# A change to a kernel

A Trainium2 kernel in Tile. Each change is traced through the code before it is run; then its result is given, and at the end why.

## The inputs

From the reference program:

~~~python
D_MODEL = 1024
BATCH = 1
SEQ = 256
DEPTH = 1
D_MIX = D_MODEL
D_S5 = D_MIX // 2
S5_GROUP = 16
N_S5_GROUPS = D_S5 // S5_GROUP
S5_STATE = 64
D_GDN = D_MIX - D_S5
GDN_HEAD_DIM = 128
N_GDN_HEADS = D_GDN // GDN_HEAD_DIM
CONV_WIDTH = 4
CHUNK = 64
D_IN = D_S5 + 4 * D_GDN + 2 * N_GDN_HEADS
N_EXPERT_GROUPS = 4
EXPERTS_PER_GROUP = 8
N_EXPERTS = N_EXPERT_GROUPS * EXPERTS_PER_GROUP
TOP_K_IN_GROUP = 2
D_EXPERT = D_MODEL // 4
N_MOD = 6
EPS = 1e-6
DEPTH_2 = 4
N_MIXERS = 3
N_A = (DEPTH_2 + 2) // 3
N_B = (DEPTH_2 + 1) // 3
N_C = DEPTH_2 // 3
D_FF = 2816
NEG_INF = -1e30
HEADS_A = 16
HEAD_DIM_A = D_MODEL // HEADS_A
LEFT_CHUNKS = 8
BAND = (LEFT_CHUNKS + 1) * CHUNK
REL_CLIP = 128
GMLP_CHUNK = 128
D_GATE = D_MODEL
GMLP_GROUPS = 8
GMLP_GROUP_DIM = D_GATE // GMLP_GROUPS
HEADS_C = 8
HEAD_DIM_C = D_MODEL // (2 * HEADS_C)
Q_BLOCK = 128
_drawn_inputs = setup_inputs
def setup_inputs(seed=0):
    out = dict(first_inputs(seed))
    for name, value in second_inputs(seed + 1).items():
        if name != "x":
            out[name + "_2"] = value
    return out
def setup_inputs(seed=0):
    import zlib
    import numpy as np
    out = dict(_drawn_inputs(seed))
    spreads = {}
    factors = {'norm1_g': 3.311,
     'lam_re': 64.0,
     's5_b_re': 4.045,
     's5_b_im': 2.887,
     's5_c_re': 3.217,
     's5_c_im': 3.653,
     'b_glu': 41.285,
     'gdn_norm_g': 3.7,
     'b_ln_g_2': 3.595,
     'b_ln_b_2': 3.162,
     'c_lambda_2': 2.888,
     'norm2_g': 5.974}
    for name, (base, spread) in spreads.items():
        noise = np.random.default_rng([zlib.crc32(name.encode()), seed]).standard_normal(out[name].shape)
        drawn = base * np.exp(spread * noise) if base else spread * noise
        out[name] = jnp.asarray(drawn.astype(out[name].dtype))
    for name, factor in factors.items():
        out[name] = (out[name] * factor).astype(out[name].dtype)
    return out
~~~

## The kernel

This version passes the check below. Parts that the changes do not touch are left out, as marked.

~~~python
import math
from contextlib import ExitStack
import concourse.bass as bass
import concourse.tile as tile
from concourse import mybir
F32 = mybir.dt.float32
F32R = mybir.dt.float32r
I32 = mybir.dt.int32
AF = mybir.ActivationFunctionType
OP = mybir.AluOpType
PSUM = bass.MemoryType.PSUM
DRAM = bass.MemoryType.DRAM
P = 128
D = 1024
KD = D // P
S = 256
NT = 2
EPS = 1e-6
D_FF = 2816
KF = D_FF // P
def view(ap, offset, dims):
    return bass.AP(tensor=ap.tensor, offset=ap.offset + offset, ap=[list(d) for d in dims])
class Net:
    def __init__(self, nc, tc, ctx):
# ... lines 25 to 32 stand in the diff
        nc.gpsimd.affine_select(out=ident, in_=ident, compare_op=OP.is_equal, fill=0.0, base=0,
                                pattern=[[-1, P]], channel_multiplier=1)
        self.ident = ident
# ... lines 36 to 40 left out
        self.mhalf = self.tile_k([P, 16], "mhalf")
        nc.gpsimd.memset(self.mhalf, -0.5)
    def tile_k(self, shape, name, dt=F32):
        return self.keep.tile(shape, dt, name=name)
    def stage(self, pool, raw, hi, lo):
        self.wp, self.nraw, self.nhi, self.nlo = pool, raw, hi, lo
    def unit(self, src, a):
        nc = self.nc
        raw = self.wp.tile([P, a, 2048 // a], F32, name="raw", bufs=self.nraw)
# ... lines 50 to 69 left out
    def mm3a(self, out, w, kk, cols, x, k, start, stop):
        nc = self.nc
        (xh, xl), (wh, wl) = x, w
        nc.tensor.matmul(out, wh[:, kk, cols], xh[:, k], start=start, stop=False)
        nc.tensor.matmul(out, wh[:, kk, cols], xl[:, k], start=False, stop=False)
        nc.tensor.matmul(out, wl[:, kk, cols], xh[:, k], start=False, stop=stop)
# ... lines 76 to 82 left out
    def split_T(self, hi, lo, k0, t, src, n, gain=None):
        nc = self.nc
        ts = slice(t * P, (t + 1) * P)
        p = self.pt.tile([P, n, P], F32, name="ptr")
        for j in range(n):
            nc.tensor.transpose(p[:, j], src[:, j * P:(j + 1) * P], self.ident)
        if gain is None:
            nc.scalar.activation(hi[:, k0:k0 + n, ts], p, AF.Copy)
            nc.vector.tensor_sub(lo[:, k0:k0 + n, ts], p, hi[:, k0:k0 + n, ts].bitcast(F32))
            return
        for j in range(n):
            g = gain[:, k0 + j:k0 + j + 1]
            nc.scalar.activation(hi[:, k0 + j, ts], p[:, j], AF.Copy, scale=g)
            nc.vector.scalar_tensor_tensor(lo[:, k0 + j, ts], p[:, j], g, hi[:, k0 + j, ts].bitcast(F32),
                                           op0=OP.mult, op1=OP.subtract)
class Blocks(Net):
    def pre(self, t, g, apply_r=False):
        nc, x = self.nc, self.x[t]
        ss = self.sm.tile([P, 1], F32, name="ss")
        nc.scalar.activation(self.junk, x, AF.Square, accum_out=ss)
        r = self.rstd(ss, D)
        if t == 0:
            self.xT = (self.actp.tile([P, KD, S], F32R, name="xTh"), self.actp.tile([P, KD, S], F32R, name="xTl"))
            self.r = {}
        self.r[t] = r
        src = x
# ... lines 109 to 116 left out
        ss = self.sm.tile([P, 2], F32, name="ss2")
# ... lines 118 to 128 left out
    def gain_cols_prep(self, ng):
        nc = self.nc
        self.gains = self.tile_k([P, 2, 96], "gains")
        for h in range(2):
            rows = self.keep.tile([96, P], F32, name="grows", bufs=1)
            nc.gpsimd.dma_start(rows, ng[2 * h:2 * h + 2].rearrange("l s (k n) -> (l s k) n", n=P))
            p = self.pt.tile([P, 96], F32, name="ptr")
            nc.tensor.transpose(p, rows, self.ident[0:96, 0:96])
            nc.vector.tensor_copy(self.gains[:, h], p)
# ... lines 138 to 140 left out
    def gain_rows(self, src, n=D, name="grow", bufs=2):
# ... lines 142 to 147 left out
    def chunk_B(self, us, t):
        p = self.ps.tile([P, 512], F32, name="acc")
        for k in range(KD):
            self.mm3(p, self.xT, k, t, us[k // 4], k % 4, slice(0, 512), k == 0, k == KD - 1)
        return p
    def chunk_A(self, us, j):
        p = self.ps.tile([P, 2, S], F32, name="acc")
        for i in range(2):
            c = slice((2 * j + i) * P, (2 * j + i + 1) * P)
            for k in range(KD):
                self.mm3a(p[:, i], us[k // 4], k % 4, c, self.xT, k, k == 0, k == KD - 1)
        return p
# ... lines 160 to 168 left out
    def out_proj(self, hT, nk, w, finish, tail=3):
        acc = [[self.ps.tile([P, 512], F32, name="acc") for n in range(2)] for t in range(NT)]
# ... lines 171 to 179 left out
        tail = min(tail, nu)
# ... lines 181 to 189 left out
    def big(self, i, shape, dt=F32):
        return self.actp.tile(shape, dt, name=f"b{i}")
# ... lines 192 to 198 left out
            p = self.pt.tile([P, 2, NT, P], F32, name="ptr")
# ... lines 200 to 222 left out
        s = self.ps.tile([P, 512], F32, name="acc")
# ... lines 224 to 239 left out
        tp = self.pt.tile([P, 384], F32, name="ptr")
# ... lines 241 to 270 left out
        qk = {}
# ... lines 272 to 281 left out
            o = self.work.tile([P, 2, S], F32, name="kT" if j else "qT", tag="t2", bufs=4)
# ... lines 283 to 299 left out
                o = self.ps.tile([P, S], F32, name="acc")
# ... lines 301 to 331 left out
            p = self.pt.tile([P, 4, P], F32, name="ptr")
# ... lines 333 to 355 left out
                p = self.ps.tile([P, 4, P], F32, name="acc")
# ... lines 357 to 365 left out
        N = 2 * D
# ... lines 367 to 400 left out
        qk, ob = {}, {}
# ... lines 402 to 404 left out
            o = self.work.tile([P, 2, S], F32, name="kT" if j else "qT", tag="t2", bufs=4)
# ... lines 406 to 412 left out
            o = [self.ps.tile([P, 2, P], F32, name="acc") for t in range(NT)]
# ... lines 414 to 440 left out
    def second_block(self, ins, done):
        I = ins
        nc = self.nc
        rbd = [self.rel_bias_prep(I["a_rel_bias_2"][j], j) for j in range(2)]
        ng = I["norm_g_2"]
# ... lines 446 to 477 left out
HALF = P
NPAIR = 16
class First(Blocks):
    def g2k(self, name, dt=F32, shape=(P, 4, P)):
        return self.f.tile(list(shape), dt, name=name, tag="g", bufs=self.ng)
# ... lines 483 to 485 left out
        p = self.pt.tile([P, n], F32, name="ptr")
# ... lines 487 to 505 left out
        self.ml = [m[:, 4 + l] for l in range(6)]
# ... lines 507 to 513 left out
        self.ones2 = f.tile([P, 2], F32, name="ones2")
# ... lines 515 to 517 left out
    def ada_rows(self, w, b, n0, lhs):
        nc = self.nc
        m = lhs(0).shape[1]
        p = self.ps.tile([m, 512], F32, name="acc")
        for h in range(2):
            raw = self.wp.tile([P, 4, 512], F32, name="raw", bufs=self.nraw)
            nc.sync.dma_start(raw, view(w, h * 512 * 6 * D + n0, [[6 * D, P], [P * 6 * D, 4], [1, 512]]))
# ... lines 525 to 539 stand in the diff
        return t
# ... lines 541 to 547 stand in the diff
        cb = [self.g2k("cb") for _ in range(2)]
        for h in range(2):
            nc.vector.tensor_copy(cb[h], self.cact[:, 4 * h:4 * h + 4].unsqueeze(2).to_broadcast([P, 4, P]))
        self.xT = (self.f.tile([P, KD, S], F32R, name="xTh"), self.f.tile([P, KD, S], F32R, name="xTl"))
        rs = []
        for t in range(NT):
            ss = self.sm.tile([P, 1], F32, name="ss")
            nc.scalar.activation(self.junk, self.x[t], AF.Square, accum_out=ss)
            rs.append(self.rstd(ss, D))
# ... lines 557 to 563 stand in the diff
            p, sh = self.ada_rows(I["w_ada"], I["b_ada"], c0, lambda k: cb[k // 4][:, k % 4])
            nc.vector.tensor_add(sh, sh, p)
            for t in range(NT):
                a = self.g2k("ain", F32, (P, 512))
                nc.vector.scalar_tensor_tensor(a, self.x[t][:, c0:c0 + 512], rs[t], gr, op0=OP.mult, op1=OP.mult)
                nc.vector.tensor_add(a, a, sh)
                self.split_T(*self.xT, 4 * h, t, a, 4)
    def s5_consts(self, I):
# ... lines 572 to 585 stand in the diff
        lr, li, step, th, a, rho, k, c, s, br, bi, fr, fi, t1, t2, den = [v[:, i] for i in range(16)]
        for i, dst in enumerate((lr, li, step)):
            self.rows_T(dst, lp[:, i])
        V, ec = nc.vector, self.ec
# ... lines 590 to 595 left out
        V.tensor_scalar(k, k, magic, None, op0=OP.add)
# ... lines 597 to 628 left out
        T = (f.tile([P, NPAIR, HALF], F32, name="tc"), f.tile([P, NPAIR, HALF], F32, name="ts"))
        nc.gpsimd.memset(T[0][:, :, 0:1], 1.0)
        nc.gpsimd.memset(T[1][:, :, 0:1], 0.0)
        n = 1
# ... lines 633 to 639 stand in the diff
            V.tensor_mul(tt, src[1], sb)
            V.tensor_sub(dst[0], dst[0], tt)
            V.tensor_mul(dst[1], src[0], sb)
# ... lines 643 to 652 left out
            V.tensor_scalar(w[:, 1, :, i], s, 2.0 * i - 1.0, None, op0=OP.mult)
# ... lines 654 to 660 stand in the diff
            nc.gpsimd.memset(bc[i], 0.0)
            for h in range(2):
                r = slice(h * 64, h * 64 + 64)
# ... lines 664 to 670 left out
        for i in range(2):
            p = self.pt.tile([P, 4, P], F32, name="ptr")
# ... lines 673 to 704 stand in the diff
                m = self.f.tile([P, 4, P], F32, name="s5m", bufs=2)
                n = self.f.tile([P, 4, P], F32, name="s5n", bufs=2)
                V.tensor_mul(m, p, cb)
# ... lines 708 to 710 left out
                rb = self.rho[:, j:j + 1].to_broadcast([P, P])
                for i in range(2):
                    V.tensor_tensor_scan(n[:, 2 * i], rb, m[:, 2 * i], 0.0, op0=OP.mult, op1=OP.add)
                cr = self.sm.tile([P, 2, 2], F32, name="carry")
                z = n[:, 0:3:2, P - 1]
                G = nc.gpsimd
# ... lines 717 to 728 stand in the diff
            for i in range(2):
                c = slice((2 * j + i) * P, (2 * j + i + 1) * P)
                for k in range(4):
                    self.mm3a(p[:, i], us, k, c, (yh, yl), k, k == 0, k == 3)
            for i in range(2):
                q = 2 * j + i
                s = self.g2k("sig", F32, (P, S))
                nc.scalar.activation(s, p[:, i], AF.Sigmoid, bias=self.pk[:, 52 + q:53 + q])
# ... lines 737 to 752 stand in the diff
        nc.vector.tensor_copy(ab, p8)
        p = self.pt.tile([P, NT, 8], F32, name="ptr")
        for t in range(NT):
            nc.tensor.transpose(p[:, t], ab[:, t * P:(t + 1) * P], self.ident[0:8, 0:8])
# ... lines 757 to 764 stand in the diff
        for t in range(NT):
            V.tensor_add(x[:, :, t], p[:, t, 0:4].rearrange("p (a c) -> p a c", a=2), dtb[:, :, t])
            V.tensor_copy(beta[:, :, t], p[:, t, 4:8].rearrange("p (a c) -> p a c", a=2))
        x, beta, al, ax, g, gc, tail, egc, tmp = map(fl, (x, beta, al, ax, g, gc, tail, egc, tmp))
# ... lines 769 to 771 left out
        V.scalar_tensor_tensor(ax, x, 0.0, ax, op0=OP.max, op1=OP.add)
        V.scalar_tensor_tensor(g, ax, -1.0, al, op0=OP.mult, op1=OP.mult)
        nc.scalar.activation(beta, beta, AF.Sigmoid)
        pg = self.pt.tile([P, 2, 8], F32, name="ptr")
# ... lines 776 to 782 left out
    def conv(self, p, i0, name):
        nc = self.nc
        a = self.g2k(name, F32, (P, 2, S))
        for h in range(2):
            w = [self.pk[:, 12 * j + i0 + h:12 * j + i0 + h + 1] for j in range(4)]
            nc.scalar.activation(a[:, h], p[:, h], AF.Copy, scale=w[3])
            for d in range(1, 4):
                nc.vector.scalar_tensor_tensor(a[:, h, d:], p[:, h, 0:S - d], w[3 - d], a[:, h, d:],
                                               op0=OP.mult, op1=OP.add)
        nc.scalar.activation(a, a, AF.Silu)
        return a
    def gdn_pair(self, hp, qT, kT, vT, sz):
# ... lines 795 to 812 stand in the diff
            A.activation(o, p, AF.Copy)
            return o
        def prod(lhs, rhs):
            p = bank()
            for i in range(4):
                T.matmul(p[:, i], lhs(i), rhs(i), start=True, stop=True)
            return p
        pk = head_T(kT)
        ssk = sm.tile([P, 4], F32, name="ssk")
        for i in range(4):
            A.activation(self.junk[:, 0:P], pk[:, i], AF.Square, accum_out=ssk[:, i:i + 1])
# ... lines 824 to 835 stand in the diff
            V.scalar_tensor_tensor(et[:, i], p[:, i], col["gc"][:, i:i + 1], self.mneg, op0=OP.subtract, op1=OP.add)
        A.activation(et, et, AF.Exp)
# ... lines 838 to 966 stand in the diff
    def moe_rows(self, I):
        nc = self.nc
        self.mrow = []
        for h in range(2):
            c0 = h * 512
            gr = self.g2k("g2r", F32, (P, 512))
# ... lines 973 to 981 left out
        ss = self.sm.tile([P, 1], F32, name="ss")
        nc.scalar.activation(self.junk, x, AF.Square, accum_out=ss)
# ... lines 984 to 992 left out
            p = self.pt.tile([P, 4, P], F32, name="ptr")
# ... lines 994 to 1002 left out
        nc.vector.tensor_tensor(o, v, m.to_broadcast([P, NT, n]), op=OP.is_equal)
# ... lines 1004 to 1006 left out
        nc.vector.tensor_tensor(o, o, w.to_broadcast([P, NT, n]), op=OP.is_equal)
        return m, o
    def moe_consts(self, I):
# ... lines 1010 to 1014 left out
        nc.gpsimd.iota(self.desc, pattern=[[-1, 8]], base=16, channel_multiplier=0,
                       allow_small_or_imprecise_dtypes=True)
# ... lines 1017 to 1023 stand in the diff
        self.before, self.ones = tri[:, 0], tri[:, 1]
    def route(self):
        nc, sm, V, A = self.nc, self.sm, self.nc.vector, self.nc.scalar
        X = mybir.AxisListType.X
        p = self.ps.tile([36, S], F32, name="acc")
# ... lines 1029 to 1032 left out
        p = self.pt.tile([P, NT, 36], F32, name="ptr")
# ... lines 1034 to 1038 left out
        m, og = self.first_max(gl, 4, self.desc[:, 0:4], "og")
# ... lines 1040 to 1042 left out
        pg = sm.tile([P, NT, 1], F32, name="pg", bufs=1)
        V.tensor_reduce(pg, e, axis=X, op=OP.add)
# ... lines 1045 to 1049 left out
        sel = sm.tile([P, NT, 8], F32, name="sel", bufs=1)
# ... lines 1051 to 1059 left out
        V.tensor_scalar(w1, w2, 1.0, None, op0=OP.add)
# ... lines 1061 to 1063 left out
        cw = sm.tile([P, NT, 8], F32, name="cw", bufs=1)
# ... lines 1065 to 1067 left out
        p = self.pt.tile([P, 3, 4], F32, name="ptr")
# ... lines 1069 to 1075 left out
        rk = sm.tile([P, NT], F32, name="rk1", bufs=1)
        V.tensor_reduce(rk, rank, axis=X, op=OP.add)
        cnt = sm.tile([P, 4], F32, name="cnt", bufs=1)
        V.tensor_copy(cnt, p[:, 2])
        self.og, self.cw, self.rk, self.cnt = og, cw, rk, cnt
        return self.gather([(g, 0.0) for g in range(NG)], "")
# ... lines 1082 to 1094 stand in the diff
            x = []
# ... lines 1096 to 1102 stand in the diff
                else:
# ... lines 1104 to 1121 stand in the diff
        nc, V, A = self.nc, self.nc.vector, self.nc.scalar
        xg, cws, back = gathered
        acc = [self.ps.tile([P, 512], F32, name="acc") for n in range(2)]
# ... lines 1125 to 1128 left out
            p = self.pt.tile([P, 2, P], F32, name="ptr")
# ... lines 1130 to 1140 left out
        for e in range(NE):
            gu, wd = weights(e)
            us = [self.unit(gu[h], 4) for h in range(2)]
            p = self.ps.tile([P, 512], F32, name="acc")
            for k in range(KD):
# ... lines 1146 to 1152 stand in the diff
            pend.append((e, h, wd))
            if len(pend) > 1:
                down(*pend.pop(0))
        down(*pend.pop(0))
        yh, yl = [self.f.tile([P, 2, 512], F32R, name=nm) for nm in ("xTh", "xTl")]
# ... lines 1158 to 1164 left out
                p = self.ps.tile([P, 512], F32, name="acc")
# ... lines 1166 to 1173 left out
        self.gt2 = self.f.tile([P, 2, 512], F32, name="cT")
# ... lines 1175 to 1185 left out
        fl = self.sm.tile([1, 2], F32, name="over", bufs=1)
# ... lines 1187 to 1203 left out
class Whole(Moe):
    def run(self, I, out):
        nc, tc, ctx = self.nc, self.tc, self.ctx
        self.dram = ctx.enter_context(tc.tile_pool(name="dram", bufs=1, space=DRAM))
        self.stage(ctx.enter_context(tc.tile_pool(name="w", bufs=2)), 3, 4, 4)
        self.junk = self.tile_k([P, D], "junk", mybir.dt.bfloat16)
# ... lines 1210 to 1223 stand in the diff
            ss = self.sm.tile([P, 1], F32, name="ss")
            nc.scalar.activation(self.junk, x, AF.Square, accum_out=ss)
# ... lines 1226 to 1241 left out
def build(nc, tc, ins, out):
    I = dict(ins)
# ... lines 1244 to 1270 left out
~~~

## The check

Each version is built for the chip and then run in the instruction-level simulator with its race detector on. The run must end, and the outputs must be finite and agree with the reference within bounds. A version can fail by a data race, a semaphore race, a deadlock, NaN or inf, wrong values, a read of memory that it has not written, or a refusal by the build. The simulator fills memory that was never written with NaN and refuses most reads of bytes that still belong to an earlier tile. Tile gives a tile its slot at its first write; tiles of one tag take their slots in the order in which the code first writes them, while other ready work may be reordered; a deadlock over slots is found when the kernel is built.

## Change 1, to the kernel above

~~~diff
--- before.py
+++ after.py
@@ -25,8 +25,6 @@
         self.nc, self.tc, self.ctx = nc, tc, ctx
         self.nt = 10
         self.keep = ctx.enter_context(tc.tile_pool(name="keep", bufs=1))
-        self.ps = ctx.enter_context(tc.tile_pool(name="ps", bufs=6, space=PSUM))
-        self.pt = ctx.enter_context(tc.tile_pool(name="pt", bufs=2, space=PSUM))
         self.sm = ctx.enter_context(tc.tile_pool(name="sm", bufs=2))
         ident = self.tile_k([P, P], "ident")
         nc.gpsimd.memset(ident, 1.0)
@@ -525,15 +523,29 @@
             for k in range(4):
                 nc.tensor.matmul(p, lhs(4 * h + k), raw[:, k], start=(h == 0 and k == 0), stop=(h == 1 and k == 3))
         bt = self.g2k("bada", F32, (m, 512))
-        nc.gpsimd.dma_start(bt, view(b, n0, [[0, m], [1, 512]]))
+        nc.scalar.dma_start(bt, view(b, n0, [[0, m], [1, 512]]))
         return p, bt
     def mod_rest(self, w, b):
         nc = self.nc
-        self.modd = self.dram.tile([1, 4 * D], F32, name="modd")
+        self.modd = self.dram.tile([8, 512], F32, name="modd")
+        cz = self.x[0][:, 0:512].rearrange("p (k n m) -> p k n m", k=KD, n=8)
+        nc.gpsimd.memset(cz, 0.0)
         for n in range(8):
-            p, bt = self.ada_rows(w, b, 2 * D + n * 512, lambda k: self.cact[:, k:k + 1])
-            nc.vector.tensor_add(bt, bt, p)
-            nc.gpsimd.dma_start(self.modd[:, n * 512:(n + 1) * 512], bt)
+            nc.gpsimd.tensor_copy(cz[:, :, n, n], self.cact)
+        bt = self.x[0][0:8, 512:1024]
+        nc.scalar.dma_start(bt, view(b, 2 * D, [[512, 8], [1, 512]]))
+        p = self.ps.tile([8, 512], F32, name="acc")
+        nc.tensor.matmul(p, self.ident[0:8, 0:8], bt, start=True, stop=False)
+        for n in range(8):
+            for h in range(2):
+                raw = self.wp.tile([P, 4, 512], F32, name="raw", bufs=self.nraw)
+                nc.sync.dma_start(raw, view(w, h * 512 * 6 * D + 2 * D + n * 512, [[6 * D, P], [P * 6 * D, 4], [1, 512]]))
+                for k in range(4):
+                    nc.tensor.matmul(p, cz[:, 4 * h + k, n], raw[:, k], start=False, stop=(n == 7 and h == 1 and k == 3))
+            yield
+        o = self.g2k("modo", F32, (8, 512))
+        nc.scalar.activation(o, p, AF.Copy)
+        nc.scalar.dma_start(self.modd, o)
     def mod_row(self, i, c0, name, width=512):
         t = self.g2k(name, F32, (P, width))
         self.nc.gpsimd.dma_start(t, view(self.modd, i * D + c0, [[0, P], [1, width]]))
@@ -541,7 +553,7 @@
     def modulated_input(self, I):
         nc = self.nc
         rows = self.g2k("crow", F32, (8, P))
-        nc.gpsimd.dma_start(rows, I["c"].rearrange("o (k n) -> (o k) n", k=KD))
+        nc.scalar.dma_start(rows, I["c"].rearrange("o (k n) -> (o k) n", k=KD))
         self.cact = self.f.tile([P, KD], F32, name="cact")
         self.rows_T(self.cact, rows)
         nc.scalar.activation(self.cact, self.cact, AF.Silu)
@@ -557,7 +569,7 @@
         for h in range(2):
             c0 = h * 512
             gr = self.g2k("g1r", F32, (P, 512))
-            nc.gpsimd.dma_start(gr, view(I["norm1_g"], c0, [[0, P], [1, 512]]))
+            nc.scalar.dma_start(gr, view(I["norm1_g"], c0, [[0, P], [1, 512]]))
             p, sc = self.ada_rows(I["w_ada"], I["b_ada"], D + c0, lambda k: cb[k // 4][:, k % 4])
             nc.vector.scalar_tensor_tensor(sc, p, 1.0, sc, op0=OP.add, op1=OP.add)
             nc.vector.tensor_mul(gr, gr, sc)
@@ -572,14 +584,14 @@
         nc, f, sm = self.nc, self.f, self.sm
         lp = self.g2k("lp", F32, (16, 3, P))
         st = self.g2k("lst", F32, (16, 2))
-        nc.gpsimd.dma_start(lp[:, 0], I["lam_re"].rearrange("(j a) p -> j (a p)", a=2))
-        nc.gpsimd.dma_start(lp[:, 1], I["lam_im"].rearrange("(j a) p -> j (a p)", a=2))
-        nc.gpsimd.dma_start(st, I["log_step"].rearrange("(j a) -> j a", a=2))
+        nc.scalar.dma_start(lp[:, 0], I["lam_re"].rearrange("(j a) p -> j (a p)", a=2))
+        nc.scalar.dma_start(lp[:, 1], I["lam_im"].rearrange("(j a) p -> j (a p)", a=2))
+        nc.scalar.dma_start(st, I["log_step"].rearrange("(j a) -> j a", a=2))
         nc.vector.tensor_copy(lp[:, 2].rearrange("j (a p) -> j a p", a=2), st.unsqueeze(2).to_broadcast([16, 2, 64]))
         pk = self.g2k("pk", F32, (56, P))
-        nc.gpsimd.dma_start(pk[0:48], I["conv_w"].rearrange("w (i n) -> (w i) n", n=P))
-        nc.gpsimd.dma_start(pk[48:52], I["s5_d"].rearrange("(i n) -> i n", n=P))
-        nc.gpsimd.dma_start(pk[52:56], I["b_glu"].rearrange("(i n) -> i n", n=P))
+        nc.scalar.dma_start(pk[0:48], I["conv_w"].rearrange("w (i n) -> (w i) n", n=P))
+        nc.scalar.dma_start(pk[48:52], I["s5_d"].rearrange("(i n) -> i n", n=P))
+        nc.scalar.dma_start(pk[52:56], I["b_glu"].rearrange("(i n) -> i n", n=P))
         self.pk = f.tile([P, 56], F32, name="pkT")
         self.rows_T(self.pk, pk)
         v = f.tile([P, 18, NPAIR], F32, name="s5v")
@@ -633,7 +645,7 @@
         while n < HALF:
             shp = [P, NPAIR, n]
             cb, sb = c.unsqueeze(2).to_broadcast(shp), s.unsqueeze(2).to_broadcast(shp)
-            tt = f.tile([P, NPAIR, HALF // 2], F32, name="uT", bufs=1)[:, :, 0:n]
+            tt = f.tile([P, NPAIR, HALF // 2], F32, name="cT", bufs=1)[:, :, 0:n]
             src = [x[:, :, 0:n] for x in T]
             dst = [x[:, :, n:2 * n] for x in T]
             V.tensor_mul(dst[0], src[0], cb)
@@ -654,7 +666,7 @@
         self.tab, self.w128 = T, (w[:, 0], w[:, 1])
         bt = [self.g2k("b_in", F32, (P, NPAIR, 16)) for _ in range(2)]
         for x, nm in zip(bt, ("s5_b_re", "s5_b_im")):
-            nc.gpsimd.dma_start(x, view(I[nm], 0, [[16, P], [2048, NPAIR], [1, 16]]))
+            nc.scalar.dma_start(x, view(I[nm], 0, [[16, P], [2048, NPAIR], [1, 16]]))
         bc = [self.g2k("bc", F32, (P, NPAIR, 32)) for _ in range(2)]
         tm = self.g2k("btm", F32, (P, NPAIR, 16))
         for i in range(2):
@@ -673,32 +685,30 @@
             for q in range(4):
                 nc.tensor.transpose(p[:, q], bc[i][:, 4 * q:4 * q + 4, :], self.ident)
             nc.scalar.activation(self.bT[:, :, i], p, AF.Copy)
-        self.cT = f.tile([P, 3, 4, P], F32, name="cT")
+        self.cT = f.tile([P, 2, 4, P], F32, name="cT")
         nc.gpsimd.memset(self.cT, 0.0)
         for i, nm in enumerate(("s5_c_re", "s5_c_im")):
             cin = self.g2k("c_in", F32, (P, 4, 2, 64))
             for h in range(2):
-                nc.gpsimd.dma_start(cin[:, :, h], view(I[nm], 0, [[64, P], [64 * P, 4], [1, 64]]))
+                nc.scalar.dma_start(cin[:, :, h], view(I[nm], 0, [[64, P], [64 * P, 4], [1, 64]]))
             p = self.pt.tile([P, 4, P], F32, name="ptr")
             for q in range(4):
                 nc.tensor.transpose(p[:, q], cin[:, q], self.ident)
-            for var, sign in (((0, 1.0), (1, -1.0)) if i == 0 else ((2, -1.0),)):
-                for h in range(2):
-                    r = slice(h * 64, h * 64 + 64)
-                    sel = lambda z: z.rearrange("p q (j h n) -> p (q j) h n", h=2, n=16)[:, :, h]
-                    nc.vector.tensor_scalar(sel(self.cT[r, var]), sel(p[r]), sign, None, op0=OP.mult)
+            for h in range(2):
+                r = slice(h * 64, h * 64 + 64)
+                sel = lambda z: z.rearrange("p q (j h n) -> p (q j) h n", h=2, n=16)[:, :, h]
+                nc.vector.tensor_scalar(sel(self.cT[r, i]), sel(p[r]), 1.0 - 2.0 * i, None, op0=OP.mult)
     def s5(self, I):
         nc = self.nc
         uT = self.uT
         tcs = [t.unsqueeze(2) for t in self.tab]
         V = nc.vector
-        y = uT
         for q in range(4):
-            py = self.ps.tile([P, S], F32, name="acc")
+            py = self.sp.tile([P, S], F32, name="py")
             for jj in range(4):
                 j = 4 * q + jj
                 ch = slice(32 * jj, 32 * jj + 32)
-                p = self.ps.tile([P, 4, P], F32, name="acc")
+                p = self.sp.tile([P, 4, P], F32, name="bu")
                 for i in range(2):
                     nc.tensor.matmul(p[:, 2 * i:2 * i + 2], self.bT[ch, q, i], uT[ch, q], start=True, stop=True)
                 cb, sb = [t[:, j].to_broadcast([P, 4, P]) for t in tcs]
@@ -717,12 +727,24 @@
                 G.tensor_tensor(cr[:, 0], z[:, ::-1], self.w128[1][:, j], op=OP.mult)
                 G.tensor_tensor(cr[:, 1], z, self.w128[0][:, j], op=OP.mult)
                 G.tensor_tensor(cr[:, 1], cr[:, 1], cr[:, 0], op=OP.add)
-                self.s5_rest(j, q, jj, m, n, cr, rb, cb, sb, py)
-            V.scalar_tensor_tensor(y[:, q], uT[:, q], self.pk[:, 48 + q:49 + q], py, op0=OP.mult, op1=OP.add)
-        nc.scalar.activation(y, y, AF.Gelu_apprx_tanh)
+                for i in range(2):
+                    V.tensor_tensor_scan(n[:, 2 * i + 1], rb, m[:, 2 * i + 1], cr[:, 1, i:i + 1],
+                                         op0=OP.mult, op1=OP.add)
+                V.tensor_mul(m, n, cb)
+                V.tensor_mul(n, n, sb)
+                V.tensor_sub(m[:, 0:2], m[:, 0:2], n[:, 2:4])
+                V.tensor_add(m[:, 2:4], m[:, 2:4], n[:, 0:2])
+                for i in range(2):
+                    nc.tensor.matmul(py[ch], self.cT[:, i, q, ch], m[:, 2 * i:2 * i + 2], start=i == 0, stop=i == 1)
+                yield
+            V.scalar_tensor_tensor(uT[:, q], uT[:, q], self.pk[:, 48 + q:49 + q], py, op0=OP.mult, op1=OP.add)
+    def glu(self, I):
+        nc, V, y = self.nc, self.nc.vector, self.uT
         yh, yl = [self.f.tile([P, 4, S], F32R, name=nm) for nm in ("tc", "ts")]
-        nc.scalar.activation(yh, y, AF.Copy)
-        V.tensor_sub(yl, y, yh.bitcast(F32))
+        for q in range(4):
+            nc.scalar.activation(y[:, q], y[:, q], AF.Gelu_apprx_tanh)
+            nc.scalar.activation(yh[:, q], y[:, q], AF.Copy)
+            V.tensor_sub(yl[:, q], y[:, q], yh[:, q].bitcast(F32))
         us = self.unit(view(I["w_glu"], 0, [[512, P], [P * 512, 4], [1, 512]]), 4)
         for j in range(2):
             p = self.ps.tile([P, 2, S], F32, name="acc")
@@ -737,16 +759,6 @@
                 V.tensor_mul(s, s, y[:, q])
                 nc.scalar.activation(self.cat[0][:, q], s, AF.Copy)
                 V.tensor_sub(self.cat[1][:, q], s, self.cat[0][:, q].bitcast(F32))
-    def s5_rest(self, j, q, jj, m, n, cr, rb, cb, sb, py):
-        nc = self.nc
-        V = nc.vector
-        ch = slice(32 * jj, 32 * jj + 32)
-        for i in range(2):
-            V.tensor_tensor_scan(n[:, 2 * i + 1], rb, m[:, 2 * i + 1], cr[:, 1, i:i + 1], op0=OP.mult, op1=OP.add)
-        V.tensor_mul(m, n, cb)
-        V.tensor_mul(n, n, sb)
-        for i, (var, src) in enumerate(((0, m[:, 0:2]), (1, n[:, 2:4]), (2, n[:, 0:2]), (2, m[:, 2:4]))):
-            nc.tensor.matmul(py[ch], self.cT[:, var, q, ch], src, start=i == 0, stop=i == 3)
     def gates(self, p8, I):
         nc, f, sm = self.nc, self.f, self.sm
         ab = self.g2k("ab", F32, (8, S))
@@ -757,8 +769,8 @@
         G = f.tile([P, 10, 2, NT, 2], F32, name="gates")
         x, beta, dtb, al, ax, g, gc, tail, egc, tmp = [G[:, i] for i in range(10)]
         for t in range(NT):
-            nc.gpsimd.dma_start(dtb[:, :, t], view(I["dt_bias"], 0, [[0, P], [2, 2], [1, 2]]))
-            nc.gpsimd.dma_start(al[:, :, t], view(I["a_log"], 0, [[0, P], [2, 2], [1, 2]]))
+            nc.scalar.dma_start(dtb[:, :, t], view(I["dt_bias"], 0, [[0, P], [2, 2], [1, 2]]))
+            nc.scalar.dma_start(al[:, :, t], view(I["a_log"], 0, [[0, P], [2, 2], [1, 2]]))
         V = nc.vector
         fl = lambda z: z.rearrange("p a b c -> p (a b c)")
         nc.gpsimd.tensor_tensor(fl(al), self.ec[:, 0:8], fl(al), op=OP.pow)
@@ -795,18 +807,18 @@
         nc, sm, T = self.nc, self.sm, self.nc.tensor
         V, A, G = nc.vector, nc.scalar, nc.gpsimd
         inst = [(t, h) for t in range(NT) for h in range(2)]
-        bank = lambda: self.ps.tile([P, 4, P], F32, name="acc")
-        tb = lambda: self.pt.tile([P, 4, P], F32, name="ptr")
         col = {k: v[:, 4 * hp:4 * hp + 4] for k, v in self.gt.items()}
         bc = lambda z: z.unsqueeze(2).to_broadcast([P, 4, P])
         over = lambda m: m.unsqueeze(1).to_broadcast([P, 4, P])
+        def bank(shape=(P, 4, P)):
+            return self.gd.tile(list(shape), F32, name="gd")
         def head_T(src):
-            p = tb()
+            p = bank()
             for i, (t, h) in enumerate(inst):
                 T.transpose(p[:, i], src[:, h, t * P:(t + 1) * P], self.ident)
             return p
         def inst_T(src, name):
-            p = tb()
+            p = bank()
             for i in range(4):
                 T.transpose(p[:, i], src[:, i], self.ident)
             o = self.g2k(name)
@@ -824,12 +836,12 @@
         rk = self.rstd(ssk, 1.0, name="rk")
         kn = self.g2k("kn")
         V.tensor_mul(kn, pk, bc(rk))
+        yield
         kb = self.g2k("kb")
         V.tensor_mul(kb, kn, bc(col["beta"]))
         knT = inst_T(kn, "knT")
         kbT = inst_T(kb, "kbT")
-        G.tensor_tensor(kb, kb, bc(col["egc"]), op=OP.mult)
-        G.tensor_tensor(kn, kn, bc(col["tail"]), op=OP.mult)
+        yield
         p = prod(lambda i: col["g"][:, i:i + 1].to_broadcast([P, P]), lambda i: self.valid)
         et, eg = self.g2k("et"), self.g2k("eg")
         for i in range(4):
@@ -838,129 +850,166 @@
         A.activation(eg, p, AF.Exp)
         egl = sm.tile([P, 4, 2], F32, name="egl")
         V.tensor_copy(egl, eg.rearrange("p i (b n) -> p i b n", b=2)[:, :, :, 63])
+        yield
         p = prod(lambda i: knT[:, i], lambda i: kbT[:, i])
-        U = self.g2k("U")
+        U = kbT
         V.tensor_mul(U, p, et)
-        p = prod(lambda i: knT[:, i], lambda i: qT[:, inst[i][1], inst[i][0] * P:(inst[i][0] + 1) * P])
-        qk = self.g2k("qk")
-        V.tensor_mul(qk, p, et)
-        qd = self.g2k("qd")
-        for t in range(NT):
-            G.tensor_tensor(qd[:, 2 * t:2 * t + 2], qT[:, :, t * P:(t + 1) * P], eg[:, 2 * t:2 * t + 2], op=OP.mult)
-        q2 = self.g2k("q2", F32, (P, 2, S))
-        A.activation(q2, qT, AF.Square)
-        pq = self.pt.tile([P, 4, 2], F32, name="ptr")
-        for i, (t, h) in enumerate(inst):
-            T.matmul(pq[:, i], q2[:, h, t * P:(t + 1) * P], self.ones2, start=True, stop=True)
-        eq = sm.tile([P, 4], F32, name="eq")
-        V.tensor_scalar(eq, pq[:, :, 0], float(P), P * EPS, op0=OP.mult, op1=OP.add)
-        rq = sm.tile([P, 4], F32, name="rq")
-        G.tensor_tensor(rq, eq, self.mhalf[:, 0:4], op=OP.pow)
         L = inst_T(U, "L")
         Dm, DT = self.g2k("Dm"), self.g2k("DT")
         V.tensor_mul(Dm, U, over(self.mu0))
         V.tensor_sub(Dm, over(self.ident), Dm)
-        G.tensor_tensor(DT, L, over(self.ml[0]), op=OP.mult)
-        G.tensor_tensor(DT, over(self.ident), DT, op=OP.subtract)
+        V.tensor_mul(DT, L, over(self.ml[0]))
+        V.tensor_sub(DT, over(self.ident), DT)
+        yield
         for l in range(1, 6):
             C = self.g2k("C")
-            G.tensor_tensor(C, L, over(self.ml[l]), op=OP.mult)
+            V.tensor_mul(C, L, over(self.ml[l]))
             p = prod(lambda i: C[:, i], lambda i: Dm[:, i])
-            Pm = self.g2k("Pm")
+            Pm = C
             A.activation(Pm, p, AF.Copy)
+            yield
             p = prod(lambda i: DT[:, i], lambda i: Pm[:, i])
             V.tensor_sub(Dm, Dm, p)
             if l < 5:
                 p = prod(lambda i: Pm[:, i], lambda i: DT[:, i])
                 V.tensor_sub(DT, DT, p)
-        pv = head_T(vT)
-        vb = self.g2k("vb")
-        V.tensor_mul(vb, pv, bc(col["beta"]))
-        p = prod(lambda i: Dm[:, i], lambda i: vb[:, i])
+            yield
+            if l == 1:
+                p = prod(lambda i: knT[:, i], lambda i: qT[:, inst[i][1], inst[i][0] * P:(inst[i][0] + 1) * P])
+                qk = et
+                V.tensor_mul(qk, p, et)
+            if l == 2:
+                qd = eg
+                for t in range(NT):
+                    G.tensor_tensor(qd[:, 2 * t:2 * t + 2], qT[:, :, t * P:(t + 1) * P], eg[:, 2 * t:2 * t + 2],
+                                    op=OP.mult)
+                q2 = qT
+                A.activation(q2, qT, AF.Square)
+                pq = bank((P, 4, 2))
+                for i, (t, h) in enumerate(inst):
+                    T.matmul(pq[:, i], q2[:, h, t * P:(t + 1) * P], self.ones2, start=True, stop=True)
+                eq = sm.tile([P, 4], F32, name="eq")
+                V.tensor_scalar(eq, pq[:, :, 0], float(P), P * EPS, op0=OP.mult, op1=OP.add)
+                rq = sm.tile([P, 4], F32, name="rq")
+                G.tensor_tensor(rq, eq, self.mhalf[:, 0:4], op=OP.pow)
+            if l == 3:
+                pv = head_T(vT)
+                for t in range(NT):
+                    V.tensor_mul(vT[:, :, t * P:(t + 1) * P], pv[:, 2 * t:2 * t + 2],
+                                 col["beta"][:, 2 * t:2 * t + 2].unsqueeze(2).to_broadcast([P, 2, P]))
+                G.tensor_tensor(kb, kb, bc(col["egc"]), op=OP.mult)
+            if l == 4:
+                G.tensor_tensor(kn, kn, bc(col["tail"]), op=OP.mult)
+        p = prod(lambda i: Dm[:, i], lambda i: vT[:, inst[i][1], inst[i][0] * P:(inst[i][0] + 1) * P])
         val = self.g2k("val")
         A.activation(val, p, AF.Copy)
         p = prod(lambda i: kb[:, i], lambda i: Dm[:, i])
         kc = self.g2k("kc")
-        A.activation(kc, p, AF.Copy)
+        V.tensor_copy(kc, p)
+        yield
         state = None
         for t in range(NT):
-            po = self.ps.tile([P, 2, P], F32, name="acc")
+            o = self.g2k("o", F32, (P, 2, P))
             for b in range(2):
                 rs = slice(b * 64, b * 64 + 64)
                 vn = val[:, 2 * t:2 * t + 2]
                 if state is not None:
-                    p = self.ps.tile([P, 2, P], F32, name="acc")
+                    p = bank((P, 2, P))
                     for h in range(2):
                         T.matmul(p[rs, h], kc[:, 2 * t + h, rs], state[:, h], start=True, stop=True)
                     V.tensor_sub(vn[rs], vn[rs], p[rs])
+                    yield
                 if (t, b) != (1, 1):
-                    p = self.ps.tile([P, 2, P], F32, name="acc")
+                    p = bank((P, 2, P))
                     for h in range(2):
                         T.matmul(p[:, h], kn[rs, 2 * t + h], vn[rs, h], start=True, stop=True)
-                    new = self.f.tile([P, 2, P], F32, name="state", bufs=2)
+                    new = self.f.tile([P, 2, P], F32, name=f"state{hp}", bufs=2)
                     if state is None:
                         V.tensor_copy(new, p)
                     else:
                         for h in range(2):
                             V.scalar_tensor_tensor(new[:, h], state[:, h], egl[:, 2 * t + h, b:b + 1], p[:, h],
                                                    op0=OP.mult, op1=OP.add)
+                    yield
+                po = bank((P, 2, P))
                 for h in range(2):
                     i = 2 * t + h
                     if state is not None:
                         T.matmul(po[rs, h], qd[:, i, rs], state[:, h], start=True, stop=False)
                     T.matmul(po[rs, h], qk[rs, i, rs], vn[rs, h], start=state is None, stop=True)
+                A.activation(o[rs], po[rs], AF.Copy)
                 state = new
             ss = sm.tile([P, 2], F32, name="oss")
             for h in range(2):
-                A.activation(self.junk[:, 0:P], po[:, h], AF.Square, accum_out=ss[:, h:h + 1])
+                A.activation(self.junk[:, 0:P], o[:, h], AF.Square, accum_out=ss[:, h:h + 1])
             r = rq[:, 2 * t:2 * t + 2]
             V.tensor_mul(ss, ss, r)
             V.tensor_mul(ss, ss, r)
             ro = self.rstd(ss, P, name="ro")
             V.tensor_mul(ro, ro, r)
-            y = self.g2k("yo", F32, (P, 2, P))
-            V.tensor_mul(y, po, ro.unsqueeze(2).to_broadcast([P, 2, P]))
-            V.tensor_mul(y, y, sz[t][:, 2 * hp:2 * hp + 2])
-            self.split_T(*self.cat, 4 + 2 * hp, t, y.rearrange("p h n -> p (h n)"), 2)
+            V.tensor_mul(o, o, ro.unsqueeze(2).to_broadcast([P, 2, P]))
+            V.tensor_mul(o, o, sz[t][:, 2 * hp:2 * hp + 2])
+            yield
+            self.split_T(*self.cat, 4 + 2 * hp, t, o.rearrange("p h n -> p (h n)"), 2)
     def mixer_first(self, I, finish):
-        nc, f = self.nc, self.f
+        nc, f, tc = self.nc, self.f, self.tc
         N = 2568
         w = I["w_in"]
         ch = lambda c0: self.cols(w, N, (c0,), 512)
-        self.s5_consts(I)
-        self.modulated_input(I)
-        us = ch(0)
-        self.uT = f.tile([P, 4, S], F32, name="uT")
-        for j in range(2):
-            nc.scalar.activation(self.uT[:, 2 * j:2 * j + 2], self.chunk_A(us, j), AF.Copy)
-        wab = self.g2k("wab", F32, (P, KD, 8))
-        nc.gpsimd.dma_start(wab, view(w, 2560, [[N, P], [P * N, KD], [1, 8]]))
-        wabs = (self.g2k("wabh", F32R, (P, KD, 8)), self.g2k("wabl", F32R, (P, KD, 8)))
-        nc.scalar.activation(wabs[0], wab, AF.Copy)
-        nc.vector.tensor_sub(wabs[1], wab, wabs[0])
-        p8 = self.ps.tile([8, S], F32, name="acc")
-        for k in range(KD):
-            self.mm3a(p8, wabs, k, slice(0, 8), self.xT, k, k == 0, k == KD - 1)
-        self.gates(p8, I)
-        qkv = {}
-        for i, nm in enumerate(("qT", "kT", "vT")):
-            us = ch(512 + 512 * i)
+        with ExitStack() as pools:
+            pool = lambda n, b: pools.enter_context(tc.tile_pool(name=n, bufs=b, space=PSUM))
+            self.ps, self.gd, self.sp, self.pt = pool("psA", 2), pool("gdA", 3), pool("s5A", 1), pool("ptA", 1)
+            self.modulated_input(I)
+            self.first_consts()
+            self.s5_consts(I)
+            us = ch(0)
+            self.uT = self.x[1].rearrange("p (q n) -> p q n", q=4)
             for j in range(2):
-                qkv[i, j] = self.conv(self.chunk_A(us, j), 4 * i + 2 * j, nm)
-        us = ch(2048)
-        gr = self.f.tile([P, P], F32, name="gdng")
-        nc.gpsimd.dma_start(gr, view(I["gdn_norm_g"], 0, [[0, P], [1, P]]))
-        sz = []
-        for t in range(NT):
-            z = self.g2k("sz")
-            nc.scalar.activation(z.rearrange("p h n -> p (h n)"), self.chunk_B(us, t), AF.Silu)
-            nc.gpsimd.tensor_tensor(z, z, gr.unsqueeze(1).to_broadcast([P, 4, P]), op=OP.mult)
-            sz.append(z)
-        self.cat = (f.tile([P, KD, S], F32R, name="xTh"), f.tile([P, KD, S], F32R, name="xTl"))
-        for hp in range(2):
-            self.gdn_pair(hp, qkv[0, hp], qkv[1, hp], qkv[2, hp], sz)
-        self.s5(I)
-        self.mod_rest(I["w_ada"], I["b_ada"])
+                nc.scalar.activation(self.uT[:, 2 * j:2 * j + 2], self.chunk_A(us, j), AF.Copy)
+            s5 = self.s5(I)
+            next(s5)
+            wab = self.g2k("wab", F32, (P, KD, 8))
+            nc.scalar.dma_start(wab, view(w, 2560, [[N, P], [P * N, KD], [1, 8]]))
+            wabs = (self.g2k("wabh", F32R, (P, KD, 8)), self.g2k("wabl", F32R, (P, KD, 8)))
+            nc.scalar.activation(wabs[0], wab, AF.Copy)
+            nc.vector.tensor_sub(wabs[1], wab, wabs[0])
+            p8 = self.ps.tile([8, S], F32, name="acc")
+            for k in range(KD):
+                self.mm3a(p8, wabs, k, slice(0, 8), self.xT, k, k == 0, k == KD - 1)
+            self.gates(p8, I)
+            qkv = {}
+            for i, nm in ((1, "kT"), (0, "qT"), (2, "vT")):
+                us = ch(512 + 512 * i)
+                for j in range(2):
+                    qkv[i, j] = self.conv(self.chunk_A(us, j), 4 * i + 2 * j, nm)
+                next(s5)
+            us = ch(2048)
+            gr = self.f.tile([P, P], F32, name="gdng")
+            nc.scalar.dma_start(gr, view(I["gdn_norm_g"], 0, [[0, P], [1, P]]))
+            sz = []
+            for t in range(NT):
+                z = self.g2k("sz")
+                nc.scalar.activation(z.rearrange("p h n -> p (h n)"), self.chunk_B(us, t), AF.Silu)
+                nc.vector.tensor_mul(z, z, gr.unsqueeze(1).to_broadcast([P, 4, P]))
+                sz.append(z)
+            self.cat = (f.tile([P, KD, S], F32R, name="xTh"), f.tile([P, KD, S], F32R, name="xTl"))
+            pairs = [self.gdn_pair(hp, qkv[0, hp], qkv[1, hp], qkv[2, hp], sz) for hp in range(2)]
+            for _ in range(self.lead):
+                next(pairs[0])
+            live = list(pairs)
+            while live:
+                for g in list(live):
+                    if next(g, 1):
+                        live.remove(g)
+            for _ in s5:
+                pass
+            for _ in self.mod_rest(I["w_ada"], I["b_ada"]):
+                pass
+        self.ps = self.ctx.enter_context(tc.tile_pool(name="ps", bufs=6, space=PSUM))
+        self.pt = self.ctx.enter_context(tc.tile_pool(name="pt", bufs=2, space=PSUM))
+        self.glu(I)
+        for t in range(NT):
+            nc.sync.dma_start(self.x[t], I["x"][t * P:(t + 1) * P, :])
         self.out_proj(lambda k: (self.cat, k), KD, I["w_out"], finish)
 NG, NE, FE = 4, 8, 256
 class Moe(First):
@@ -1017,7 +1066,7 @@
         self.slot = f.tile([P, P], F32, name="slot")
         nc.gpsimd.iota(self.slot, pattern=[[1, P]], base=0, channel_multiplier=0,
                        allow_small_or_imprecise_dtypes=True)
-        tri = f.tile([P, 2, P], F32, name="tri")
+        tri = self.g2k("tri", F32, (P, 2, P))
         nc.gpsimd.memset(tri, 1.0)
         nc.gpsimd.affine_select(out=tri[:, 0], in_=tri[:, 0], compare_op=OP.is_gt, fill=0.0, base=0,
                                 pattern=[[1, P]], channel_multiplier=-1)
@@ -1082,13 +1131,13 @@
     def gather(self, passes, tag):
         nc, V, A = self.nc, self.nc.vector, self.nc.scalar
         n = len(passes)
-        pg = self.f.tile([P, NT, n, P], F32R, name="uT")
+        pg = [self.g2k("pg", F32R, (P, n, P)) for _ in range(NT)]
         for t in range(NT):
             for i, (g, base) in enumerate(passes):
                 if g is None:
-                    V.tensor_scalar(pg[:, t, i], self.slot, base, self.rk[:, t:t + 1], op0=OP.add, op1=OP.is_equal)
+                    V.tensor_scalar(pg[t][:, i], self.slot, base, self.rk[:, t:t + 1], op0=OP.add, op1=OP.is_equal)
                 else:
-                    V.tensor_scalar(pg[:, t, i], self.slot, self.rk[:, t:t + 1], self.og[:, t, g:g + 1],
+                    V.tensor_scalar(pg[t][:, i], self.slot, self.rk[:, t:t + 1], self.og[:, t, g:g + 1],
                                     op0=OP.is_equal, op1=OP.mult)
         xg = []
         for part in range(2):
@@ -1096,7 +1145,7 @@
             for k in range(KD):
                 p = self.ps.tile([P, n * P], F32, name="acc")
                 for t in range(NT):
-                    nc.tensor.matmul(p, self.mi[part][:, t, k * P:(k + 1) * P], pg[:, t], start=t == 0, stop=t == 1)
+                    nc.tensor.matmul(p, self.mi[part][:, t, k * P:(k + 1) * P], pg[t], start=t == 0, stop=t == 1)
                 o = self.g2k("xg", F32R, (P, n * P))
                 if k % 2:
                     V.tensor_copy(o, p)
@@ -1104,18 +1153,18 @@
                     A.activation(o, p, AF.Copy)
                 x.append(o)
             xg.append(x)
-        pf = pg.bitcast(F32)
+        pf = [x.bitcast(F32) for x in pg]
         p = self.pt.tile([P, n, 8], F32, name="ptr")
         for i in range(n):
             for t in range(NT):
-                nc.tensor.matmul(p[:, i], pf[:, t, i], self.cw[:, t], start=t == 0, stop=t == 1)
+                nc.tensor.matmul(p[:, i], pf[t][:, i], self.cw[:, t], start=t == 0, stop=t == 1)
         cws = self.sm.tile([P, n, 8], F32, name="cws", bufs=1)
         V.tensor_copy(cws, p)
         back = self.f.tile([P, n, S], F32R, name="bT")
         for t in range(NT):
             p = self.pt.tile([P, n, P], F32, name="ptr")
             for i in range(n):
-                nc.tensor.transpose(p[:, i], pf[:, t, i], self.ident)
+                nc.tensor.transpose(p[:, i], pf[t][:, i], self.ident)
             A.activation(back[:, :, t * P:(t + 1) * P], p, AF.Copy)
         return xg, cws, back
     def experts(self, group, weights, gathered, i):
@@ -1146,7 +1195,7 @@
                 wh, wl = us[k // 4]
                 for s, (a, w) in enumerate(((x[0], wh), (x[0], wl), (x[1], wh))):
                     nc.tensor.matmul(p, a[k], w[:, k % 4], start=k == 0 and s == 0, stop=k == KD - 1 and s == 2)
-            s = self.f.tile([P, 256], F32, name="state", bufs=2)
+            s = self.f.tile([P, 256], F32, name="state0", bufs=2)
             A.activation(s, p[:, 0:256], AF.Silu)
             h = self.g2k("hexp", F32, (P, 256))
             V.scalar_tensor_tensor(h, p[:, 256:512], cws[:, i, e:e + 1], s, op0=OP.mult, op1=OP.mult)
@@ -1210,14 +1259,13 @@
         self.x = [self.tile_k([P, D], f"x{t}") for t in range(NT)]
         for t in range(NT):
             nc.sync.dma_start(self.x[t], I["x"][t * P:(t + 1) * P, :])
-        self.gain_cols_prep(I["norm_g_2"])
         with tc.tile_pool(name="f", bufs=1) as self.f:
-            self.ng = 18
-            self.first_consts()
+            self.ng, self.lead = 21, 10
             self.mixer_first(I, lambda t, acc: self.first_residual(t, acc, I))
             self.moe(I)
         self.work = ctx.enter_context(tc.tile_pool(name="work", bufs=2))
         self.actp = ctx.enter_context(tc.tile_pool(name="act", bufs=1))
+        self.gain_cols_prep(I["norm_g_2"])
         gf = self.gain_rows(I["normf_g"])
         for t in range(NT):
             x = self.x[t]
~~~

### Trace

1. The hunks, in order.
- `Net.__init__`: the `ps` (6) and `pt` (2) PSUM pools go.
- `ada_rows`, `modulated_input`, `s5_consts`, `gates`: loads move from the GpSimd queue to the scalar queue.
- `mod_rest`: becomes a generator using `self.x[0]` as scratch, with `modd` as `[8, 512]`.
- `s5_consts`: `tt` moves to tag `cT`; `self.cT` shrinks to two planes.
- `s5`: a generator with pool `sp` (tags `py`, `bu`), a sum before the matmul, `uT` updated in place. `glu` is split off.
- `gdn_pair`: a generator with pool `gd`; `kbT`, `C`, `et`, `eg`, `qT`, `vT` are reused in place; the state tag is per pair.
- `mixer_first`: temporary pools, `uT` in `self.x[1]`, interleaved pairs, x reloaded.
- MoE: `tri` and `pg` move to tag `g`; an expert tile becomes `state0`.
- `run`: `ng` 21, `lead` 10, `first_consts` and `gain_cols_prep` moved.

2. PSUM banks. `pool("psA", 2), pool("gdA", 3), pool("s5A", 1), pool("ptA", 1)`. `sp` has two tags, so two banks: 2+3+2+1 = 8. The Trainium skill's PSUM page gives 8 banks of 2 KiB per partition. The largest tile, `[P, 4, P]` F32, is 2 KiB. The stack closes before `ps` (6) and `pt` (2) open, again 8. These two enter `self.ctx` while `f` is open and outlive it, but `f` is SBUF and they are PSUM. No printed line makes that order illegal.

3. Does any code use `self.ps` or `self.pt` before they exist? `gain_cols_prep` uses `self.pt`; it now follows the `f` block, after the second `self.pt` is set. `first_consts` and `s5_consts` run inside the stack. `modulated_input` now precedes `first_consts`: its printed body uses `ident`, `junk`, `rows_T`, `rstd` and its own tiles. `rstd` and most of `rows_T` are left out. `s5_consts`, which needs `ec`, still comes after `first_consts`.

4. `mod_rest`. `cz` is `[P, 8, 8, 8]` over 512 columns, zeroed, and `cz[:, :, n, n]` takes `cact`, `[P, 8]`. The stationary `cz[:, 4 * h + k, n]` is `[P, 8]` with only column n nonzero, so row n of `p` gets chunk n and other rows get zero. n=0, h=0, k=0 follows the identity matmul (`start=True`), which writes the bias into all 8 rows × 512 columns; n=4 adds to row 4; n=7, h=1, k=3 has `stop=True`. The bias view starts at 2048 and spans 8×512 to 6144 = 6D. The identity is `[8, 8]`, `bt` has 8 partitions: legal. No VectorE or ScalarE seed is placed in PSUM, so the skill's warning on seeds does not bite.
`modd` row n at flat n·512 equals the old layout, and `mod_row` reads `i * D + c0`, at most 4096 elements in.

5. Scratch in x. `self.x[0]` is last needed in `modulated_input` (the `ain` lines), and `self.x[1]` likewise before `uT` is written. Who restores them? `nc.sync.dma_start(self.x[t], I["x"]...)` after `glu`, the last reader of `uT`, and before `out_proj` calls `finish`. Tile sees both as accesses to one tile and orders them. Closed.

6. `s5` arithmetic. After the scans `m = n*c` and `n = n*s`; then `m[0:2] -= n[2:4]` and `m[2:4] += n[0:2]`. The old four products were Cre·m01, −Cre·n23, −Cim·n01, −Cim·m23. The new planes are +Cre and, by `1.0 - 2.0 * i`, −Cim: the same sum. For jj=0..3, `py[ch]` is one 32-partition quadrant each, so each `start` clears only its own quadrant's bits.
Four `next(s5)` calls finish j=0..3; the remaining trips run after the pairs. `tc`, `ts` are first retaken in `glu`. Tag `cT`: `tt` is 16×64 floats, 4 KiB; `self.cT` is 2×4×128 floats, 4 KiB; `gt2` is 4 KiB. `tt` is finished before `self.cT` is zeroed.

7. In-place reuse in `gdn_pair`. `U = kbT` is written after `prod` read `kbT`. `Pm = C` is written after the product that read `C`. At l=1 `qk = et` follows U's read of `et` and reads the raw `qT`. At l=2 `qd` reads `eg` and `qT`, `egl` was taken earlier, and only then is `qT` squared. At l=3 all four transposes read `vT` before it is overwritten; `pv[:, 2t+h]` lands at `vT[:, h, tP:]`, the index the `val` product uses. `kb` is scaled at l=3, after `kbT` and before `kc`; `kn` at l=4, after `knT` and before the state products. Same values as before.

8. State loop. (0,0): `state` is None, `new` is written, `po[rs]` has `start=True`. (0,1) and (1,0) read the old `state` in `po` after `new` is written: two live tiles, `bufs=2`, separate tags per pair. (1,1): no `new`, the old one serves. `po` is written and read on `rs` only, and `o` has both halves before the full read. For h=1 the `start` clears bits of h=0, whose group is already stopped. Closed.

9. Can tag `g` run out of 21 slots? Before the pairs, 6 conv tiles and 2 `sz` are live. Pair 0 alone peaks in segment 4: qT, vT, kn, kb, knT, kbT, et, eg, L, Dm plus DT = 11; with pair 1's 3 and `sz`, 16. After yield 10 pair 0 holds vT, kn, kb, et, eg, L, Dm, DT = 8. Rounds then give:
- round 1: 9 + 4 + 2 = 15.
- round 3: 9 + 8 + 2 = 19.
- round 4: pair 0 drops L, DT, C to 6; pair 1 reaches 11: 19.
- round 5: pair 0 peaks at 7 against 10, then 5 against 11: 19 at most.
- later pair 0 has at most 6 with `o`, and pair 1 declines.

The peak is 19, so program order always has a slot.

10. Other slots under interleaving. `egl` and `rq` live across yields, one per pair, and `sm` has 2. `ssk`, `rk`, `oss`, `ro` end inside a segment. No `gd` tile is live across a yield, so 3 banks suffice. With `pt` at one buffer, the `gates` tile `p` is last read in the `beta` line before `pg` is written. `next(g, 1)` returns None at a yield and 1 at the end, so the loop terminates.

11. `gather`: 2 `pg` + 16 `xg` = 18 of 21. The old 18 slots held 16 `xg` beside whatever else was live, at most 2; adding 2 `pg` and `tri` gives at most 21. `pg[t]` is `[P, n, P]` F32R as `pg[:, t]` was.

12. Legality and space. GpSimd touches `cz`, `cact`, `eg`, `qT`, `kb`, `kn`: all SBUF. Scalar-queue loads neither cast nor accumulate, which the DMA page of the Trainium skill would reserve for GpSimd. Space in `f`: +6 KiB `g`, +2 KiB state, −4 `uT`, −2 `cT`, −1 `tri`: about +1 KiB; the total cannot be formed.

13. Weighing. No fault follows from the printed lines. The riskiest new access is the reuse of `self.x[1]` as `uT`, closed by the reload after `self.glu(I)`; next is slot pressure, closed at 19 of 21. What remains is the left-out helpers and total space. The forecast is that the version passes.

Verdict before the run: it passes the check (chance of passing: 87 in 100).

### Result

The version passed the check.

## Why change 1 passed

A near version deadlocked:

~~~text
DeadlockException: Deadlock detected!
Tile grows_5988 (needed by I-5989, InstDMACopy from kernel.py::132) is waiting for a slot of tag 'grows' (without tag= or offset=, a tile's tag is its name) of pool 'keep' (bufs=1); all of that tag's slots are held by grows_5983.
Tile L_1322 (needed by I-1323, InstActivation from kernel.py::810) is waiting for a slot of tag 'g' of pool 'f' (bufs=18); all of that tag's slots are held by eg_1287, eg_1302, et_1286, et_1301, kbT_1263, kbT_1279, kb_1249, kb_1265, knT_1256, knT_1272, kn_1231, kn_1247, qT_892, qT_951, sz_1159, sz_1187, vT_1049, vT_1108.
[cut]
~~~

From that version to this one (the hunks that bear on the fault; 7 others are left out):

~~~diff
--- before.py
+++ after.py
@@ -632,5 +646,5 @@
             shp = [P, NPAIR, n]
             cb, sb = c.unsqueeze(2).to_broadcast(shp), s.unsqueeze(2).to_broadcast(shp)
-            tt = f.tile([P, NPAIR, HALF // 2], F32, name="uT", bufs=1)[:, :, 0:n]
+            tt = f.tile([P, NPAIR, HALF // 2], F32, name="cT", bufs=1)[:, :, 0:n]
             src = [x[:, :, 0:n] for x in T]
             dst = [x[:, :, n:2 * n] for x in T]
@@ -672,5 +686,5 @@
                 nc.tensor.transpose(p[:, q], bc[i][:, 4 * q:4 * q + 4, :], self.ident)
             nc.scalar.activation(self.bT[:, :, i], p, AF.Copy)
-        self.cT = f.tile([P, 3, 4, P], F32, name="cT")
+        self.cT = f.tile([P, 2, 4, P], F32, name="cT")
         nc.gpsimd.memset(self.cT, 0.0)
         for i, nm in enumerate(("s5_c_re", "s5_c_im")):
@@ -949,5 +964,5 @@
             self.s5_consts(I)
             us = ch(0)
-            self.uT = f.tile([P, 4, S], F32, name="uT")
+            self.uT = self.x[1].rearrange("p (q n) -> p q n", q=4)
             for j in range(2):
                 nc.scalar.activation(self.uT[:, 2 * j:2 * j + 2], self.chunk_A(us, j), AF.Copy)
@@ -980,4 +995,6 @@
             self.cat = (f.tile([P, KD, S], F32R, name="xTh"), f.tile([P, KD, S], F32R, name="xTl"))
             pairs = [self.gdn_pair(hp, qkv[0, hp], qkv[1, hp], qkv[2, hp], sz) for hp in range(2)]
+            for _ in range(self.lead):
+                next(pairs[0])
             live = list(pairs)
             while live:
@@ -1112,11 +1132,11 @@
         nc, V, A = self.nc, self.nc.vector, self.nc.scalar
         n = len(passes)
-        pg = self.f.tile([P, NT, n, P], F32R, name="uT")
+        pg = [self.g2k("pg", F32R, (P, n, P)) for _ in range(NT)]
         for t in range(NT):
             for i, (g, base) in enumerate(passes):
                 if g is None:
-                    V.tensor_scalar(pg[:, t, i], self.slot, base, self.rk[:, t:t + 1], op0=OP.add, op1=OP.is_equal)
+                    V.tensor_scalar(pg[t][:, i], self.slot, base, self.rk[:, t:t + 1], op0=OP.add, op1=OP.is_equal)
                 else:
-                    V.tensor_scalar(pg[:, t, i], self.slot, self.rk[:, t:t + 1], self.og[:, t, g:g + 1],
+                    V.tensor_scalar(pg[t][:, i], self.slot, self.rk[:, t:t + 1], self.og[:, t, g:g + 1],
                                     op0=OP.is_equal, op1=OP.mult)
         xg = []
@@ -1241,5 +1261,5 @@
             nc.sync.dma_start(self.x[t], I["x"][t * P:(t + 1) * P, :])
         with tc.tile_pool(name="f", bufs=1) as self.f:
-            self.ng = 18
+            self.ng, self.lead = 21, 10
             self.mixer_first(I, lambda t, acc: self.first_residual(t, acc, I))
             self.moe(I)
~~~

The place at issue is tag `g` of pool `f` while the two `gdn_pair` generators overlap. In the near version both advance in lockstep with 18 slots. After three segments each pair holds qT, vT, kn, kb, knT, kbT, et and eg; with two `sz` tiles that is 8 + 8 + 2 = 18, exactly the holders the message prints. `L` needs a nineteenth. Of these, `kbT` would free first, but its reuse `U` is read again by the `Dm` multiply, which comes after `L`. The `grows` wait is likely only a follower.

The rule, as the check states it, is that tiles of one tag are first written in code order and a cycle over slots fails the build.

Here `for _ in range(self.lead):` runs pair 0 alone for ten segments, to 8 live tiles, before pair 1 starts. Counted by program order, the peak is then 18 against `self.ng, self.lead = 21, 10`. Extra slots alone would not do (not run): in lockstep, pair 1's `Dm` would be tile 10 + 10 + 2 = 22.

The three added slots cost 6 KiB per partition. `uT` moving into `self.x[1]`, with `tt` and `pg` leaving that tag, returns 4 KiB; `cT` with two planes returns 2 KiB.

On a chip. No chip run of this version is shown, and a pass in the simulator leaves that open.

The trace in hindsight. Step 9 decided it: it counted tag `g` under the lead, though with overcounts. "DT = 11" in segment 4 is 10, since `kbT` is last read for `Dm`; 11 comes in segment 5 with `C`. Round 1's "9 + 4 + 2 = 15" is 14, because `kT` is spent before `kn` is written. Round 3's 19 is 18, because `L` is last read for the final `C`. Round 4's "pair 1 reaches 11: 19" is 10 and 18. Round 5's "peaks at 7" is 6, as `vT` is spent before `val`. "The peak is 19" is therefore 18.

Step 11 inferred its other holders from the old 18 slots, and steps 3 and 12 left helpers and total space open; the pass settles these for the build and simulator.

To carry over. When generators that share one slot tag are interleaved, count the live tiles of all of them at every first write of that tag against the tag's slots, freeing each tile at its last access (read or write) in code order; check the stagger as well as the slot count.
